# A change to a kernel

A Trainium2 kernel in raw Bass. Each change is traced through the code before it is run; then its result is given, and at the end why.

## The inputs

From the reference program:

~~~python
D_MODEL = 1024
BATCH = 1
SEQ = 512
DEPTH = 1
RET_HEADS = 4
RET_QK_DIM = 128
RET_V_DIM = 256
RET_CHUNK = 128
RET_QK_WIDTH = RET_HEADS * RET_QK_DIM
RET_V_WIDTH = RET_HEADS * RET_V_DIM
ROPE_BASE = 10000.0
SGU_GROUPS = 4
SGU_GROUP_DIM = 256
SGU_CHUNK = 128
SGU_WIDTH = SGU_GROUPS * SGU_GROUP_DIM
IN_WIDTHS = (RET_QK_WIDTH, RET_QK_WIDTH, RET_V_WIDTH, RET_V_WIDTH, SGU_WIDTH, SGU_WIDTH, D_MODEL, D_MODEL)
IN_WIDTH = 7168
IN_SPLITS = (512, 1024, 2048, 3072, 4096, 5120, 6144)
PEER_HEADS = 8
PEER_N_KEYS = 128
PEER_N_EXPERTS = PEER_N_KEYS * PEER_N_KEYS
PEER_KEY_DIM = 256
PEER_HALF = PEER_KEY_DIM // 2
PEER_TOPK = 16
PEER_TOKEN_BLOCK = 128
N_MOD = 6
EPS = 1e-6
_first_inputs = first_inputs
_narrow_inputs = first_inputs
DEPTH_2 = 2
CTX_LEN = 256
GRID_W = 64
BLOCK = 128
WINDOW = 128
NEG_INF = -1e30
H_A = 8
HKV_A = 2
G_A = H_A // HKV_A
HD_A = 64
SCALE_A = HD_A ** -0.5
H_B = 8
Q_LORA = 384
KV_LORA = 256
NOPE_B = 64
ROPE_B = 32
V_B = 64
W_C = 512
def setup_inputs(seed=0):
    out = dict(first_inputs(seed))
    for name, value in second_inputs(seed + 1).items():
        if name != "x":
            out[name + "_2"] = value
    return out
def setup_inputs(seed=0):
    import zlib
    import numpy as np
    out = dict(_drawn_inputs(seed))
    spreads = {}
    factors = {'c_2': 2.751,
     'ctx_2': 42.282,
     'c_ctx_2': 41.87,
     'b_mod_2': 8.0,
     'g_pre_2': 8.0,
     'g_post_2': 8.0,
     'sink_2': 8.0,
     'g_qa_2': 64.0,
     'w_qb_2': 37.139,
     'g_kva_2': 64.0,
     'w_kvb_2': 36.604,
     'conv_w_2': 2.753}
    for name, (base, spread) in spreads.items():
        noise = np.random.default_rng([zlib.crc32(name.encode()), seed]).standard_normal(out[name].shape)
        drawn = base * np.exp(spread * noise) if base else spread * noise
        out[name] = jnp.asarray(drawn.astype(out[name].dtype))
    for name, factor in factors.items():
        out[name] = (out[name] * factor).astype(out[name].dtype)
    return out
~~~

## The kernel

This version passes the check below. Parts that the changes do not touch are left out, as marked.

~~~python
import numpy as np
import concourse.bass as bass
from concourse import mybir
from contextlib import ExitStack
P = 128
D = 1024
T = 512
C = 256
A = T + C
KD = D // P
TX, TA = T // P, A // P
EPS = 1e-6
RET_H, RET_DK, RET_DV = 4, 128, 256
# ... lines 14 to 17 left out
HA, HDA, HB, NOPE, ROPE, VB = 8, 64, 8, 64, 32, 64
# ... lines 19 to 24 left out
RING = 8
QUAD, QUADS = 32, 4
# ... lines 27 to 29 left out
KEY_FIRST = (4, 0, 1, 2, 3)
# ... lines 31 to 41 left out
ROWS = 4
# ... lines 43 to 82 left out
        self.jobs, self.by_key, self.ranks = [], {}, {"A": 0, "V": 0}
# ... lines 84 to 86 left out
    def chunk(self, key, what, split=True):
# ... lines 88 to 98 left out
    def job(self, key, owner, frees=(), bank=None):
        j = Job()
        j.key, j.owner, j.fill, j.rank = key, owner, len(self.jobs), self.ranks[owner]
        j.bank = j.fill % RING if bank is None else bank
        j.before = self.in_bank.get(j.bank)
# ... lines 104 to 107 left out
        assert key not in self.by_key
        self.by_key[key] = j
# ... lines 110 to 124 left out
def make_plan():
    p = Plan()
    def lin(key, what, owner, n, cols=("x",)):
# ... lines 128 to 131 left out
    def rows(key, what, owner, beside, means=False):
# ... lines 133 to 172 left out
    for name, at in (("g_ret", 2048), ("u", 3072)):
# ... lines 174 to 183 left out
    for gate, at, name in (("gate_a", 5120, "ret_out"), ("gate_b", 6144, "sgu_out")):
# ... lines 185 to 226 left out
    for l in range(LAYERS):
        upd = l < LAYERS - 1
        xc = ("x", "c") if upd else ("x",)
# ... lines 230 to 418 left out
class Counts:
    def __init__(self, eng, plan):
        self.eng, self.plan = eng, plan
# ... lines 422 to 425 left out
    def inc(self, sem):
        self.made[sem.name] = self.made.get(sem.name, 0) + 1
        self.last = sem
        return 1
    def own(self):
        return self.last, self.at(self.last, self.made[self.last.name])
# ... lines 432 to 436 left out
    def reading(self, sem, key):
        return self.at(sem, self.plan.by_key[key].rank + 1)
# ... lines 439 to 442 left out
        return (v_used, self.plan.summing[c]) if c in self.plan.summing else (filled, self.plan.free[c])
def build(nc, plan, d, out):
# ... lines 445 to 453 left out
    with ctx:
        def sb(name, shape, dt=f32):
            return ctx.enter_context(nc.sbuf_tensor(name, shape, dt))
# ... lines 457 to 485 left out
        bank = [ctx.enter_context(nc.psum_tensor(f"bank{b}", [P, 512], f32)) for b in range(RING)]
        def sem(name):
            return ctx.enter_context(nc.semaphore(name))
        filled = sem("filled")
        act_read, dve_read = sem("act_read"), sem("dve_read")
        act_step, dve_step = sem("act_step"), sem("dve_step")
# ... lines 492 to 515 left out
        keys_ready = sem("keys_ready")
        turned = sem("turned")
# ... lines 518 to 532 left out
        qk_ready, kx_ready = sem("qk_ready"), sem("kx_ready")
# ... lines 534 to 555 left out
        R1, G1 = place("R1", F0 + 16384, 3, T), place("G1", F0 + 17920, 2, T)
# ... lines 557 to 567 left out
        cosR, sinR = tab[:, 0:T], tab[:, T:2 * T]
        decay = tab[:, 2 * T:6 * T].rearrange("p (h t) -> p h t", h=RET_H)
# ... lines 570 to 579 left out
        cv, ca, cb, kk1, kk2, gg, cpos, cpa = (
# ... lines 581 to 590 left out
        rows = place("rows", X0, ROWS, D)
# ... lines 592 to 606 left out
        R4 = place("R4", B0, 3, T)
# ... lines 608 to 625 left out
        SG, SG2 = place("SG", B0 + 19200, 2, A), place("SG2", B0 + 6144, 2, A)
# ... lines 627 to 636 left out
        cosA, sinA, cosB, sinB = (tab[:, k * T:(k + 1) * T] for k in range(4))
# ... lines 638 to 654 left out
        def _(sp):
# ... lines 656 to 700 left out
            sp.dma_start(tab[:, 0:2 * T], d["tab1"][:, 0:2 * T]).then_inc(tab_loaded, 16)
# ... lines 702 to 784 left out
        def _(pe):
# ... lines 786 to 939 left out
            first = by_tile([(("qk", f), ("qk", f), slice(0, T)) for f in range(2)], H1)
# ... lines 941 to 963 left out
            pe.wait_ge(keys_ready, k.next(keys_ready))
# ... lines 965 to 970 left out
            def means():
                pe.wait_ge(act_read, k.reading(act_read, ("y", RET_H - 1, 1)))
# ... lines 973 to 975 left out
            pe.wait_ge(ysq_ready, k.next(ysq_ready, 2 * RET_H))
# ... lines 977 to 982 left out
            for name in ("g_ret", "u"):
                for f in range(8):
                    linear((name, f, "x"), (name, f), H1, slice(0, T))
                    if name == "g_ret" and f == 1:
                        pe.wait_ge(var_ready, k.next(var_ready))
                        for h in range(RET_H):
# ... lines 989 to 1056 left out
            sums = [plan.by_key[("V", dd)] for dd in range(KD)]
            for c in range(NK):
                wh, wl = halves(("V", c))
                pe.wait_ge(t_split, k.next(t_split))
                for dd in V_ORDER:
# ... lines 1062 to 1066 left out
                    for n, (a, r) in enumerate(pairs):
                        mm = nc.tensor.matmul(bank[sums[dd].bank][:, 0:TN], a, r, start=c == 0 and n == 0,
# ... lines 1069 to 1071 left out
            for dd in V_ORDER:
                nc.tensor.transpose(bank[sums[dd].bank][:, TN:T], acc[:, 0, dd * P:(dd + 1) * P], consts["ident"][:, :])\
                    .then_inc(filled, 1)
            def first_sums():
                q = T // QUADS
                both = [plan.by_key[key] for key in (("pre", 0, "x"), ("final",))]
# ... lines 1078 to 1080 left out
                bp, bf = (bank[job.bank] for job in both)
# ... lines 1082 to 1095 left out
            for l in range(LAYERS):
                upd = l < LAYERS - 1
                xc = ("x", "c") if upd else ("x",)
# ... lines 1099 to 1129 left out
                def queries_a():
                    for f in KEY_FIRST:
                        for c in xc:
                            linear(("qa", l, f, c), ("qa", l, f), H2[c], own_cols(c))
                def values_a():
                    for c in xc:
                        linear(("va", l, c), ("va", l), H2[c], own_cols(c))
                def values_out():
                    pe.wait_ge(act_read, k.reading(act_read, ("va", l, xc[-1])))
# ... lines 1139 to 1155 left out
                def attend_a():
                    us = units("A", l)
                    n = len(us) // 2
                    for i in range(n + 2):
                        if i < n and us[2 * i][1] == 0:
                            pe.wait_ge(qk_ready, k.next(qk_ready, 1 if i else 2))
# ... lines 1162 to 1181 left out
                            pe.wait_ge(act_read, k.reading(act_read, ("T", "A", l, 2 * j + 1, 1 if len(tiles) > 4 else 0)
                                                           if j else ("vat", l, "c")))
# ... lines 1184 to 1190 left out
                def project(h):
# ... lines 1192 to 1194 left out
                    for c in xc:
# ... lines 1196 to 1201 left out
                def attend_b():
                    us = units("B", l)
                    n = len(us) // 2
                    for i in range(n + 2):
                        if i < n and us[2 * i][1] == 0:
# ... lines 1207 to 1209 left out
                            if h + 1 < HB:
                                project(h + 1)
                            pe.wait_ge(qk_ready, k.next(qk_ready))
# ... lines 1213 to 1226 left out
                            pe.wait_ge(act_read, k.reading(act_read, ("T", "B", l, 2 * j + 1, 1 if len(tiles) > 4 else 0)))
# ... lines 1228 to 1234 left out
                def z_gate(b, f):
                    for c in xc:
                        linear((("z", b, l), f, c), (("z", b, l), f), H2[c], own_cols(c))
                def branch(b):
                    for f in range(2, 4):
                        z_gate(b, f)
                    for f in range(4):
                        pe.wait_ge(inv_ready, k.next(inv_ready))
                        for c in xc:
# ... lines 1244 to 1249 left out
                def merge(b):
                    def gate(f):
                        for c in xc:
                            linear(("gate", b, l, f, c), ("gate", b, l, f), H2[c], own_cols(c))
                    gate(0)
                    for f in range(8):
# ... lines 1256 to 1259 left out
                        wh, wl = (w.rearrange("p a b -> p (a b)").rearrange("p (k n) -> p k n", k=4)
                                  for w in halves(("br", b, l, f // 2)))
                        f0 = (f % 2) * P
                        for c in xc:
# ... lines 1264 to 1267 left out
                            product(("br", b, l, f, c), slice(0, T if c == "x" else C), pairs)
# ... lines 1269 to 1272 left out
                for f in range(QL):
                    for c in xc if f else ("x",):
# ... lines 1275 to 1294 left out
                for f in range(4):
                    for name in ("cc", "uc", "bc", "zc"):
                        for c in xc:
# ... lines 1298 to 1334 left out
                if upd:
                    post_sums("x")
                    pe.wait_ge(ch_ready, k.next(ch_ready, KD))
                    keys_c = in_halves(("qa", l + 1, 4, "c"), ("kac", l + 1), H2["c"], own_cols("c"))
# ... lines 1339 to 1343 left out
        def _(act):
# ... lines 1345 to 1347 left out
            def high(n):
# ... lines 1349 to 1352 left out
                act.activation(WH[:, n % SLOTS, :, :].rearrange("p a b -> p (a b)"),
                               WR[:, c % SLOTS, :, :].rearrange("p a b -> p (a b)"), ACT.Copy)\
                    .then_inc(w_hi, k.inc(w_hi))
            split = [0]
            def ahead(key):
                while split[0] <= min(plan.by_key[key].split, len(plan.splits) - 1):
# ... lines 1359 to 1364 left out
            def filled_at(key):
                ahead(key)
                return k.filling(filled, key)
            def dve_at(key):
                ahead(key)
                return k.reading(dve_read, key)
            def out_of(key, dst, src_cols, func=ACT.Copy, rows=P, **kw):
                act.wait_ge(filled, filled_at(key))
                j = plan.by_key[key]
                assert j.owner == "A" and k.made.get(act_read.name, 0) == j.rank, key
                src = src_cols(bank[j.bank]) if callable(src_cols) else bank[j.bank][0:rows, src_cols]
                act.activation(dst, src, func, **kw).then_inc(act_read, k.inc(act_read))
            def square(src, dst, j, w):
                act.activation(dst[:, j, 0:w], src[:, j, 0:w], ACT.Square).then_inc(sq_ready, k.inc(sq_ready))
            def sqrt_table(n):
                act.activation(warm[:, n:n + 1], epsc[:, 0:1], ACT.Sqrt)
            def root(key, r_, w, n):
                out_of(key, r_[:, 0:w // QUADS], slice(0, w // QUADS), ACT.Sqrt,
                       scale=QUAD * QUAD / n, bias=epsq[:, 0:1])
            def spread_norm(key, r_, w):
                q = w // QUADS
                for g in SPREAD[:2]:
                    out_of((*key, "to", g), r_[:, g * q:(g + 1) * q], slice(0, q))
            def shift(x, hi, scale, bias):
                for j in range(KD):
                    act.wait_ge(xr_ready, k.next(xr_ready))
                    act.activation(x[:, j, 0:T], x[:, j, 0:T], ACT.Identity,
                                   scale=scale(j), bias=bias(j)).then_inc(act_step, k.inc(act_step))
                    act.wait_ge(*k.own())
                    act.activation(hi[:, j, :], x[:, j, 0:T], ACT.Copy).then_inc(t_hi, k.inc(t_hi))
# ... lines 1395 to 1402 left out
            def high_tile(dst, src):
                act.activation(dst, src, ACT.Copy).then_inc(t_hi, k.inc(t_hi))
# ... lines 1405 to 1414 left out
            def vectors(j):
                if j >= 2:
                    act.wait_ge(filled, filled_at(("folded", j - 2)))
                out_of(("vectors", j), mrow[:, j % 2, :], slice(0, 256))
# ... lines 1419 to 1427 left out
                vectors(j)
                shifted(j - 1)
                if j == KD - 2:
                    high(LOOK)
                    split[0] = LOOK + 1
            shifted(KD - 1)
            act.wait_ge(cond_loaded, 16)
            act.activation(cond[:, :], cond[:, :], ACT.Silu).then_inc(cond_ready, k.inc(cond_ready))
            dma(tab[:, 2 * T:3072], d["tab1"][:, 2 * T:3072]).then_inc(decay_loaded, 16)
# ... lines 1437 to 1446 stand in the diff
            for h in range(RET_H):
                for e in range(2):
                    out_of(("y", h, e), yT1[:, 2 * h + e, :], slice(0, T))
            act.wait_ge(dve_read, dve_at(("s", RET_H - 1, TX - 1)))
            dma(tab[:, 0:2 * D], d["conds"][:, :]).then_inc(conds_loaded, 16)
            for pair in range(4):
                if pair == 1:
                    act.wait_ge(conds_loaded, 16)
                    act.activation(tab[:, 0:2 * D], tab[:, 0:2 * D], ACT.Silu).then_inc(cond_ready, k.inc(cond_ready))
                for t in range(TX):
                    out_of(("sv", pair, t), SV[:, t, pair * 256:(pair + 1) * 256], slice(0, 256), ACT.Gelu)
                if pair == 2:
                    for f in range(2 * RET_H):
                        act.wait_ge(dve_read, dve_at(("mean", f // 2)))
# ... lines 1461 to 1463 left out
            out_of(("var",), ST[:, 0, 0, :], slice(0, T), ACT.Sqrt, scale=QUAD * QUAD / RET_DV, bias=epsq[:, 0:1])
            for f in range(8):
                if f >= 2:
                    act.wait_ge(g_used, k.next(g_used))
                out_of(("g_ret", f, "x"), G1[:, f % 2, :], slice(0, T), ACT.Silu)
            for f in range(8):
                out_of(("u", f, "x"), uT[:, f, :], slice(0, T), ACT.Gelu)
# ... lines 1471 to 1475 left out
            for f in range(8):
                if f >= 2:
                    act.wait_ge(dve_read, dve_at(("ret_out", f - 2, "x")))
                out_of(("gate_a", f, "x"), G1[:, f % 2, :], slice(0, T), ACT.Sigmoid)
            act.wait_ge(filled, filled_at(("ret_out", 7, "x")))
            for f in range(8):
                high_tile(uh[:, f, :], uT[:, f, :])
            for f in range(10):
                if f < 8:
                    act.wait_ge(dve_read, dve_at((("sgu_out", f - 2) if f >= 2 else ("ret_out", f + 6)) + ("x",)))
                    out_of(("gate_b", f, "x"), G1[:, f % 2, :], slice(0, T), ACT.Sigmoid)
# ... lines 1487 to 1493 left out
            for f in range(8):
                act.wait_ge(dve_read, dve_at(("w_out", f, "x")))
# ... lines 1496 to 1507 left out
            for f in range(17):
                for g in (0, 1) if f == 0 else (f + 1,) if f < 15 else ():
                    if g >= 2:
                        act.wait_ge(filled, filled_at(("sc", g - 2)))
                    out_of(("pq", g), Q2[:, g % 2, :], slice(0, T))
                if f == 2:
                    spread_norm(("ctx",), rt[:, T:A], C)
                if f == 0:
                    for half in range(2):
                        out_of(("ht", half), hT[:, half * 512:(half + 1) * 512], slice(0, 512))
                if f:
                    out_of(("sc", f - 1), S2[:, :, f - 1, :], lambda b: b[:, :].rearrange("p (t n) -> p t n", t=TX))
# ... lines 1520 to 1525 left out
            def hot_weights(tt, q):
                n = tt * (P // 4) + q
                act.wait_ge(hot_keys, n + 1)
                for t in range(4):
                    c = 4 * q + t
                    hot = hotA[:, n % HOTS, t, :]
                    act.activation(hot, hot, ACT.Copy, scale=KT[:, tt % 2, 2, c:c + 1]).then_inc(hot_a, k.inc(hot_a))
            def gates_out(tt, q):
# ... lines 1534 to 1538 left out
                out_of(("g", tt, q), Gs[:, sl, :, (n % 4) * 4:(n % 4) * 4 + 4].rearrange("p k t -> p t k"),
# ... lines 1540 to 1545 left out
            for b in range(NK):
# ... lines 1547 to 1553 left out
                out_of(("U", b), geU[:, b % 2, :], slice(0, TN), ACT.Gelu)
# ... lines 1555 to 1584 left out
            dma(tab[:, 0:4 * T + 3 * P], d["tab2"][:, :]).then_inc(tab2_loaded, 16)
            act.wait_ge(filled, k.filling(filled, ("V", KD - 1)))
            dma(X2[:, 0:4, T:A], d["ctx"][:, 0:4, :]).then_inc(rest_loaded, 16)
            for j in V_ORDER:
                act.wait_ge(dve_read, dve_at(("V", j)))
                square(X2, X2W, j, T)
            for l in range(LAYERS):
                upd = l < LAYERS - 1
                xc = ("x", "c") if upd else ("x",)
                w = A if upd else T
                def latent(key, f, c):
                    out_of(((key, l), f, c), LAT[:, f + (QL if key == "latkv" else 0), xcols(c)], own_cols(c))
                def rows_kept(tiles):
                    for j in tiles:
                        out_of(("xrow", j), XR[:, :, j * P:(j + 1) * P], lambda b: b[:, :].rearrange("p (t n) -> p t n", t=TX))
                if l == 0:
                    latent("latkv", 0, "c")
                    out_of(("pre", l, "x"), rt[:, 0:T // QUADS], slice(0, T // QUADS), ACT.Sqrt,
                           scale=QUAD * QUAD / D, bias=epsx[:, 0:1])
                    root(("final",), rk, T, D)
                    latent("latkv", 1, "c")
                else:
                    for j in range(KD):
                        act.wait_ge(res_ready, k.next(res_ready))
                        square(X2, X2W, j, T)
                        if j == 1:
                            out_of(("qa", l, 4, "c"), kc, slice(0, C))
# ... lines 1612 to 1619 left out
                        if j == 7:
                            out_of(("krb", l, "c"), KR[0:QKB, 0, T:A], slice(0, C), rows=QKB)
                    root(("pre", l, "x"), rt, T, D)
                    rows_kept(LATE_ROWS[2])
                spread_norm(("pre", l, "x"), rt, T)
                for j in range(KD):
                    if l and j == 2:
                        out_of(("va", l, "c"), vc, slice(0, C))
# ... lines 1628 to 1638 stand in the diff
                    if j >= 2:
                        act.wait_ge(filled, filled_at(("Y", kind, l, j - 2)))
                    for s in range(2):
                        u = 2 * j + s
                        tiles = us[u][3] - us[u][2] + 2
                        for part in range(2):
                            t0, t1 = 4 * part, min(tiles, 4 * part + 4)
                            if t1 > t0:
                                out_of(("T", kind, l, u, part),
                                       PT[kind][j % 2][:, s, t0:t1, :].rearrange("p a b -> p (a b)"),
                                       slice(0, (t1 - t0) * P))
                def softmax_row(kind, us, u):
                    h, qb, lo, hi = us[u]
                    row = Srow[kind][u % 4][:, 0:(hi - lo) * P + C]
                    act.wait_ge(dve_read, dve_at(("S", kind, l, u, 1)))
                    act.activation(row, row, ACT.Exp, scale=-1.0, bias=least[:, qb, h:h + 1],
                                   accum_out=total[:, qb, h:h + 1]).then_inc(p_ready, k.inc(p_ready))
                def attend_a():
                    us = units("A", l)
                    n = len(us) // 2
                    for i in range(n + 2):
# ... lines 1660 to 1663 left out
                        if i == 1:
                            for c in xc:
                                out_of(("va", l, c), vT[:, 0, xcols(c)], slice(0, T if c == "x" else C))
                            rows_out("A", us, 0)
                            out_of(("vat", l, "x"), vA[:, 0:TX, :], lambda b: b[:, :].rearrange("p (t n) -> p t n", t=TX))
                            out_of(("vat", l, "c"), vA[:, TX:TA, :], lambda b: b[:, 0:C].rearrange("p (t n) -> p t n", t=2))
                        if i == n:
# ... lines 1671 to 1673 left out
                            act.wait_ge(filled, filled_at(("Y", "A", l, n - 2)))
# ... lines 1675 to 1678 left out
                def project(h):
                    if h >= 2:
                        us = units("B", l)
                        old = max(n for n, u in enumerate(us) if u[0] == h - 2)
                        act.wait_ge(filled, filled_at(("S", "B", l, old, 1)))
                    elif h == 0:
                        act.wait_ge(kx_ready, k.next(kx_ready))
                    if upd:
                        out_of(("hq", l, h, "c"), QH[0:QKB, h % 2, T:A], slice(0, C), rows=QKB)
                    for c in ("x", "c") if h % 2 == 0 else ():
                        n_ = T if c == "x" else C
                        act.wait_ge(filled, filled_at(("hk", l, h, c)))
                        act.activation(keys_of(h + 1)[0:NOPE, xcols(c)],
                                       bank[plan.by_key[("hk", l, h, c)].bank][NOPE:2 * NOPE, 0:n_], ACT.Copy)\
                            .then_inc(act_step, k.inc(act_step))
                        act.wait_ge(*k.own())
                        out_of(("hk", l, h, c), keys_of(h)[0:NOPE, xcols(c)], slice(0, n_), rows=NOPE)
                    act.activation(keys_of(h)[NOPE:QKB, :], KR[NOPE:QKB, 0, :], ACT.Copy).then_inc(kr_ready, k.inc(kr_ready))
                def attend_b():
                    us = units("B", l)
                    n = len(us) // 2
                    for i in range(n + 2):
                        if i < n and us[2 * i][1] == 0:
                            if us[2 * i][0] == 0:
                                project(0)
                            if us[2 * i][0] + 1 < HB:
# ... lines 1705 to 1711 left out
                        if i == n:
                            act.wait_ge(filled, filled_at(("Y", "B", l, n - 2)))
# ... lines 1714 to 1717 left out
                def z_gate(b, f):
                    for c in xc:
                        out_of((("z", b, l), f, c), yT[:, f, xcols(c)], slice(0, T if c == "x" else C), ACT.Silu)
                def branch(b):
                    for f in range(2, 4):
                        z_gate(b, f)
                    for f in range(4):
                        act.wait_ge(dve_read, dve_at(("yt", b, l, f, xc[-1])))
                        high_tile(y2h[:, f, 0:w], yT[:, f, 0:w])
                    merge(b)
                def merge(b):
                    for f in range(8):
                        if f >= 2:
                            act.wait_ge(dve_read, dve_at(("br", b, l, f - 2, xc[-1])))
                        for c in xc:
                            out_of(("gate", b, l, f, c), SG[:, f % 2, xcols(c)], slice(0, T if c == "x" else C),
# ... lines 1734 to 1742 left out
                if l == 0:
                    out_of(("krb", l, "c"), KR[0:QKB, 0, T:A], slice(0, C), rows=QKB)
# ... lines 1745 to 1755 left out
                for f in range(QL):
                    for c in xc if f else ("x",):
# ... lines 1758 to 1764 left out
                for t in range(TA):
                    out_of(("vb", l, t), vB[:, t, :], slice(0, 512))
# ... lines 1767 to 1775 left out
                for f in range(5):
                    if f < 4:
                        if f >= 2:
                            act.wait_ge(c_ready, k.at(c_ready, 4 * l + f - 1))
                        for c in xc:
                            out_of(("cc", l, f, c), C1[:, f % 2, xcols(c)], slice(0, T if c == "x" else C))
                        for c in xc:
                            out_of(("zc", l, f, c), C2[:, f % 2, xcols(c)], slice(0, T if c == "x" else C), ACT.Silu)
# ... lines 1784 to 1786 left out
                if not upd:
                    for half in range(2):
                        out_of(("postrow", half), post_row[:, half * 512:(half + 1) * 512], slice(0, 512))
# ... lines 1790 to 1792 left out
                act.wait_ge(filled, filled_at(("gate", 2, l, 7, xc[-1])))
                for f in range(8):
                    ahead(("br", 2, l, f, xc[-1]))
# ... lines 1796 to 1801 left out
                def projected(key, f, c, last):
                    n_ = T if c == "x" else C
                    act.wait_ge(filled, filled_at(key))
                    act.activation(OS[:, f, xcols(c)], bank[plan.by_key[key].bank][:, 0:n_], ACT.Square)\
                        .then_inc(sq_ready if last else os_ready, k.inc(sq_ready if last else os_ready))
                    out_of(key, OF[:, f, xcols(c)], slice(0, n_), ACT.Identity,
                           scale=post[:, l, 0 if c == "x" else 1, f:f + 1])
# ... lines 1809 to 1815 left out
                for pair in range(4) if not upd else ():
                    for t in range(TX):
                        key = (("wo", l), pair, t)
                        act.wait_ge(filled, filled_at(key))
                        act.activation(squared[:, pair, t, :], bank[plan.by_key[key].bank][:, 0:256], ACT.Square,
# ... lines 1821 to 1824 left out
                        if pair == 3:
# ... lines 1826 to 1829 left out
                            act.activation(rootq[:, t:t + 1], sumq[:, pair, t:t + 1], ACT.Sqrt, scale=1.0 / D,
# ... lines 1831 to 1855 left out
        def _(dve):
# ... lines 1857 to 1894 left out
            def ahead(key):
                while split[0] <= min(plan.by_key[key].split, len(plan.splits) - 1):
# ... lines 1897 to 1905 left out
            def bank_of(key):
                ahead(key)
                dve.wait_ge(filled, k.filling(filled, key))
                j = plan.by_key[key]
                assert j.owner == "V" and k.made.get(dve_read.name, 0) == j.rank, key
                return bank[j.bank]
            def low_tile(dst, src, hi):
                dve.wait_ge(t_hi, k.next(t_hi))
                v.tensor_tensor(dst, src, hi.bitcast(f32), ALU.subtract).then_inc(t_split, k.inc(t_split))
# ... lines 1915 to 1932 left out
            def spread_norm(key, r_, w):
                q = w // QUADS
                for g in SPREAD[2:]:
                    v.tensor_copy(r_[:, g * q:(g + 1) * q], bank_of((*key, "to", g))[:, 0:q])\
                        .then_inc(dve_read, k.inc(dve_read))
                dve.wait_ge(*k.own())
                dve.wait_ge(act_read, act_at((*key, "to", SPREAD[1])))
# ... lines 1940 to 1992 left out
                shifted_low(j - 1)
                modulated(j)
                if j == KD - 2:
                    low(LOOK)
                    split[0] = LOOK + 1
            shifted_low(KD - 1)
            dve.wait_ge(small_loaded, k.at(small_loaded, 16 * len(CONSTS)))
            dve.wait_ge(tab_loaded, k.at(tab_loaded, 16))
# ... lines 2001 to 2012 stand in the diff
                for jt in range(TX):
                    if h >= 2:
                        dve.wait_ge(filled, k.filling(filled, ("y", h - 2, 1)))
                    b = bank_of(("s", h, jt))
                    v.tensor_tensor(ST[:, h % 2, jt, jt * P:T], b[:, 0:T - jt * P], decay[:, h, 0:T - jt * P],
                                    ALU.mult).then_inc(dve_read, k.inc(dve_read))
            for h in range(RET_H):
                b = bank_of(("mean", h))
# ... lines 2021 to 2030 left out
            for t in range(TX):
                done = ln_row if t == TX - 1 else dve_step
                v.bn_aggr(mv[:, t, :], stats[:, t, :, :].rearrange("p a b -> p (a b)")).then_inc(done, k.inc(done))
# ... lines 2034 to 2048 left out
            for h in range(RET_H):
                b = bank_of(("spread", h))
                for e in range(2):
                    f = 2 * h + e
                    done = dve_read if e else dve_step
                    v1(yT1[:, f, :], yT1[:, f, :], V("retg", f), b[:, :], ALU.mult, ALU.mult).then_inc(done, k.inc(done))
            normed_y = k.own()
            dve.wait_ge(*scaled_rows)
            for f in range(8):
# ... lines 2058 to 2062 left out
                v.tensor_tensor(yT1[:, f, :], yT1[:, f, :], G1[:, f % 2, :], ALU.mult).then_inc(g_used, k.inc(g_used))
# ... lines 2064 to 2079 left out
            for f in range(8):
                dve.wait_ge(act_read, act_at(("gate_a", f, "x")))
                v.tensor_tensor(M1[:, f, :], bank_of(("ret_out", f, "x"))[:, :], G1[:, f % 2, :], ALU.mult)\
# ... lines 2083 to 2085 left out
            for f in range(10):
                if f < 8:
                    dve.wait_ge(act_read, act_at(("gate_b", f, "x")))
                    tmp = (rk if f % 2 else rt)[:, 0:T]
                    v.tensor_tensor(tmp, bank_of(("sgu_out", f, "x"))[:, :], G1[:, f % 2, :], ALU.mult)\
                        .then_inc(dve_read, k.inc(dve_read))
                    dve.wait_ge(*k.own())
                    v.tensor_tensor(M1[:, f, :], M1[:, f, :], tmp, ALU.add).then_inc(gated, k.inc(gated))
# ... lines 2094 to 2148 left out
            def choose(tt):
# ... lines 2150 to 2199 left out
                yield v.tensor_copy(ca, cpa.bitcast(u32)).then_inc(dve_step, k.inc(dve_step))
# ... lines 2201 to 2205 left out
                yield v.tensor_copy(cb, cpa.bitcast(u32)).then_inc(dve_step, k.inc(dve_step))
                dve.wait_ge(*k.own())
                yield v1(cb, cb, float(4 - NC1 // 4), ca, ALU.add, ALU.subtract).then_inc(dve_step, k.inc(dve_step))
# ... lines 2209 to 2211 left out
                yield v.tensor_tensor(cb, cb, kk2, ALU.mult).then_inc(dve_step, k.inc(dve_step))
                yield v.tensor_copy(kk1, cpa.bitcast(u32)).then_inc(dve_step, k.inc(dve_step))
                dve.wait_ge(*k.own())
                yield v.tensor_tensor(ca, ca, cb, ALU.add).then_inc(dve_step, k.inc(dve_step))
# ... lines 2216 to 2219 left out
                yield v.tensor_copy(cb, cpos.bitcast(u32)).then_inc(dve_step, k.inc(dve_step))
                dve.wait_ge(*k.own())
                yield v.tensor_tensor(cb, cb, kk1, ALU.subtract).then_inc(dve_step, k.inc(dve_step))
# ... lines 2223 to 2226 left out
                for s, pos, dst in ((0, ca, kk1), (1, cb, kk2)):
# ... lines 2228 to 2238 left out
                    yield v.tensor_reduce(dst.rearrange("p h j -> p (h j)"), work, AX, ALU.add)\
# ... lines 2240 to 2242 left out
            def gates(done):
# ... lines 2244 to 2248 left out
                v.tensor_tensor(gg, gg, gsum[:, 0, 8:16].unsqueeze(2).to_broadcast([P, PH, PK]), ALU.mult)\
                    .then_inc(done, k.inc(done))
# ... lines 2251 to 2257 left out
            def dot(i):
                r = rows[:, i % ROWS, :]
# ... lines 2260 to 2262 left out
            def weighted(i):
                a, r = acc[:, i % 2, :], rows[:, i % ROWS, :]
# ... lines 2265 to 2366 left out
            for l in range(LAYERS):
                upd = l < LAYERS - 1
                xc = ("x", "c") if upd else ("x",)
# ... lines 2370 to 2377 left out
                if l == 0:
                    inverted(("final",), rk, T)
                    spread_norm(("final",), rk, T)
                    for f in range(8):
                        v1(X2[:, f, 0:T], X2[:, f, 0:T], V("final", f), rk[:, 0:T], ALU.mult, ALU.mult)\
                            .then_inc(res_ready, k.inc(res_ready))
                def queries_a():
                    for i, f in enumerate(KEY_FIRST):
# ... lines 2386 to 2397 stand in the diff
                    us = units("A", l)
                    n = len(us) // 2
                    for i in range(n + 2):
                        if 2 <= i < n:
                            u = 2 * i - 3
                            dve.wait_ge(filled, k.filling(filled, ("T", "A", l, u, 1 if us[u][3] - us[u][2] > 2 else 0)))
                        for u, part in scores_of(us, 2 * i, 2 * i + 1) if i < n else ():
                            h, qb, lo, hi = us[u]
                            nl = (hi - lo) * P
# ... lines 2407 to 2435 left out
                def project(h):
# ... lines 2437 to 2449 left out
                    v.tensor_tensor(q_, q_, t_[NOPE:QKB, 0:T], ALU.add)\
                        .then_inc(qk_ready, k.inc(qk_ready))
                def attend_b():
                    us = units("B", l)
                    n = len(us) // 2
                    for i in range(n + 2):
                        if i < n and us[2 * i][1] == 0:
                            if us[2 * i][0] == 0:
                                project(0)
                            if us[2 * i][0] + 1 < HB:
# ... lines 2460 to 2477 left out
                        if i >= 2:
                            h = us[2 * (i - 2)][0]
                            b = bank_of(("Y", "B", l, i - 2))
                            for s in range(2):
                                qb = us[2 * (i - 2) + s][1]
                                done = dve_read if s else dve_step
                                v.tensor_copy(YT[VB * (h % 2):VB * (h % 2 + 1), h // 2, qb * P:(qb + 1) * P],
                                              b[VB * s:VB * (s + 1), 0:P]).then_inc(done, k.inc(done))
# ... lines 2486 to 2490 left out
                def merge(b):
                    for f in range(8):
# ... lines 2493 to 2495 left out
                        for j in LOWS[f] if b == 2 else ():
                            sum_low(xc[-1], j)
                        for c in xc:
                            n_ = T if c == "x" else C
                            dve.wait_ge(act_read, act_at(("gate", b, l, f, c)))
                            s_ = SG[:, f % 2, xcols(c)]
                            p_ = bank_of(("br", b, l, f, c))[:, 0:n_]
# ... lines 2503 to 2505 left out
                            else:
# ... lines 2507 to 2509 left out
                                done = dve_step if b < 2 else gated if c == "x" else gated_c
                                v.tensor_tensor(m_, m_, t_, ALU.add).then_inc(done, k.inc(done))
# ... lines 2512 to 2516 left out
                def branch(b):
# ... lines 2518 to 2520 left out
                    for f in range(4):
                        dve.wait_ge(act_read, act_at((("z", b, l), f, xc[-1])))
# ... lines 2523 to 2525 left out
                        for c in xc:
# ... lines 2527 to 2549 left out
                for j in range(QL):
                    v1(LAT[:, j, 0:w], LAT[:, j, 0:w], V(f"qa{l}", j), rt[:, 0:w], ALU.mult, ALU.mult)\
# ... lines 2552 to 2559 left out
                for f in range(4):
# ... lines 2561 to 2585 left out
                    for c, _, n_ in spans:
                        dve.wait_ge(act_read, act_at(("zc", l, f, c)))
                        done = c_ready if c == xc[-1] else dve_step
                        v.tensor_tensor(y[:, xcols(c)], y[:, xcols(c)], C2[:, f % 2, xcols(c)], ALU.mult)\
                            .then_inc(done, k.inc(done))
# ... lines 2591 to 2594 left out
                for f in range(6, 8):
                    sum_low(xc[-1], f)
                def squares_added(key, f, c):
                    ahead(key)
                    if 1 <= f < KD - 1:
                        dve.wait_ge(os_ready, k.next(os_ready, 2 if f == 1 else 1))
                        done = os_summed if f == KD - 2 else dve_step
                        if f > 1:
                            dve.wait_ge(*added[c])
                        v.tensor_tensor(OS[:, 0, xcols(c)], OS[:, 0, xcols(c)], OS[:, f, xcols(c)], ALU.add)\
                            .then_inc(done, k.inc(done))
                        added[c] = k.own()
                def residual(f, c, done):
# ... lines 2608 to 2610 left out
                    v.tensor_tensor(X2[:, f, xcols(c)], X2[:, f, xcols(c)], OF[:, f, xcols(c)], ALU.add)\
                        .then_inc(done, k.inc(done))
# ... lines 2613 to 2675 left out
def lay_chunk(what, a):
# ... lines 2677 to 2683 left out
        at = rest[0] + rest[1] * P
        return tiles_of(a[kind][0][:, at:at + P])
    if kind == "in2":
        at = rest[1] + (rest[2] * P if len(rest) > 2 else 0)
        return tiles_of(a["w_in_2"][rest[0]][:, at:at + P])
    if kind == "qa":
# ... lines 2690 to 2692 left out
        return tiles_of(np.concatenate([w[:, h * HDA:(h + 1) * HDA] for h in (f, f + 4)], axis=1))
    if kind == "za":
        w, f = a["w_in_2"][rest[0]][:, IN_AT["za"]:], rest[1]
        return tiles_of(np.concatenate([w[:, h * HDA:(h + 1) * HDA] for h in (f, f + 4)], axis=1))
    if kind == "U":
        return tiles_of(a["peer_u"][0][rest[0] * P:(rest[0] + 1) * P].T)
    if kind == "br":
# ... lines 2700 to 2706 left out
    if kind == "krb":
# ... lines 2708 to 2710 left out
        out[:, :, QKB:P] = np.roll(out[:, :, NOPE:QKB], ROPE // 2, axis=2)
        return out.reshape(P, KD * P)
    if kind == "vb":
        w = a["w_kvb_2"][rest[0]].reshape(KVL * P, HB, NOPE + VB)[:, :, NOPE:]
        return tiles_of(w.reshape(KVL * P, HB * VB))
    if kind == "hb":
# ... lines 2717 to 2719 left out
        out[:, 0:QL * P] = tiles_of(np.concatenate([w, np.roll(w[:, NOPE:], ROPE // 2, axis=1)], axis=1))
        if h % 2 == 0:
            w = np.concatenate([a["w_kvb_2"][l][:, g * (NOPE + VB):g * (NOPE + VB) + NOPE] for g in (h, h + 1)], axis=1)
# ... lines 2723 to 2726 left out
    return v.reshape(-1, P).T
def shape_constants():
    f = np.float32
    consts = np.concatenate([np.eye(P, dtype=f), np.tile(np.arange(P, dtype=f), (P, 1))], axis=1)
    pos = np.arange(T, dtype=f)
    inv = (f(10000.0) ** (-np.arange(64, dtype=f) * f(2.0) / f(128))).astype(f)
    ang = (pos[:, None] * inv[None, :]).astype(f)
    cos, sin = np.cos(ang).astype(f).T, np.sin(ang).astype(f).T
# ... lines 2735 to 2741 stand in the diff
        iv = (f(10000.0) ** (-np.arange(0, ax, 2, dtype=f) / f(ax))).astype(f)
        an = np.concatenate([row[:, None] * iv, c[:, None] * iv], axis=-1).astype(f)
        return np.cos(an).astype(f).T, np.sin(an).astype(f).T
    ca, sa = axial(HDA)
    cb, sb_ = axial(ROPE)
    one, zero = np.ones((NOPE, T), f), np.zeros((NOPE, T), f)
# ... lines 2748 to 2754 stand in the diff
    import concourse.bacc as bacc
    from concourse.bass_utils import run_bass_kernel_spmd
    a = {n: np.asarray(v) for n, v in inputs.items()}
    plan = make_plan()
    weights = np.empty((len(plan.row_of), P, KD * P), np.float32)
    for n, row in plan.row_of.items():
        weights[row] = lay_chunk(plan.chunks[n], a)
    parts = [columns(a["b_ada"][0]), columns(a["b_mod_2"][0]), columns(a["b_mod_2"][1]),
# ... lines 2763 to 2771 left out
    consts, tab1, tab2 = shape_constants()
    def spread(v):
        return np.tile(v.reshape(1, -1), (P, 1))
    arrays = {
        "cond": spread(a["c"][0]), "conds": spread(np.concatenate([a["c_2"][0], a["c_ctx_2"]])),
        "wvec": np.stack([tiles_of(np.concatenate([ada[:, at:at + P] for at in (j * P, D + j * P)], axis=1))
                          for j in range(KD)]),
        "weights": weights, "vec": np.concatenate(parts, axis=1), "consts": consts, "tab1": tab1, "tab2": tab2,
# ... lines 2780 to 2794 left out
~~~

## The check

Each version is built for the chip and then run in the instruction-level simulator with its race detector on. The run must end, and the outputs must be finite and agree with the reference within bounds. A version can fail by a data race, a semaphore race, a deadlock, NaN or inf, wrong values, a read of memory that it has not written, or a refusal by the build. The simulator fills memory that was never written with NaN and refuses most reads of bytes that still belong to an earlier tile. The race detector takes semaphore waits and drains, with what follows from them, as order. Queue order serves between TensorE's matmuls and transposes, except in the row-tile case below; on another engine it does not order a compute instruction's write after an earlier compute instruction's read, whatever the distance. It also counts as data races, when nothing orders them, two engines on one PSUM bank and 32-partition quadrant, reads included; two matmuls from different row tiles of one tiling mode into one bank and quadrant; and two Pool instructions in which different Q7 cores both read or both write the same 16 partitions, the cores being counted from each operand's start partition. A wait on an engine's compute instruction covers its earlier compute instructions. Most reads of SBUF or PSUM bytes last written under another tensor's name are refused, padding included.

## Change 1, to the kernel above

~~~diff
--- before.py
+++ after.py
@@ -1437,10 +1437,15 @@
             for dst, src in ((bs, "bs"), (ws.rearrange("p g t -> p (g t)"), "ws"), (lng[:, :], "lng"), (lnb[:, :], "lnb")):
                 dma(dst, d[src][:, :]).then_inc(sgu_loaded, 16)
             for f in range(8):
-                if f >= 3:
+                if f >= 2:
                     ahead(("qk", f - 1))
-                    act.wait_ge(turned, f - 2)
-                out_of(("qk", f), R1[:, f % 3, :], slice(0, T), scale=1.0 if f < 4 else RET_DK ** -0.5)
+                    act.wait_ge(turned, f - 1)
+                by = 1.0 if f < 4 else RET_DK ** -0.5
+                act.wait_ge(filled, filled_at(("qk", f)))
+                b = bank[plan.by_key[("qk", f)].bank]
+                act.activation(R1[:, f % 2, :], b[:, :], ACT.Copy, scale=by).then_inc(act_step, k.inc(act_step))
+                act.activation(G1[0:64, f % 2, :], b[64:P, :], ACT.Copy, scale=by).then_inc(act_step, k.inc(act_step))
+                out_of(("qk", f), G1[64:P, f % 2, :], slice(0, T), rows=64, scale=by)
             for pair in range(4):
                 for t in range(TX):
                     out_of(("v", pair, t), Vr[:, t, pair * 256:(pair + 1) * 256], slice(0, 256))
@@ -1628,11 +1633,21 @@
                     shift_x(l, j)
                 def queries_a():
                     for i, f in enumerate(KEY_FIRST):
-                        if i >= 3:
+                        if i >= 2:
                             ahead(("qa", l, KEY_FIRST[i - 1], xc[-1]))
-                            act.wait_ge(turned, RET_H * 2 + 5 * l + i - 2)
+                            act.wait_ge(qk_ready, (HB + len(KEY_FIRST)) * l + HB + i - 1)
                         dst = qA[:, f, :] if f < 4 else kA[:, 0, :]
-                        out_of(("qa", l, f, "x"), R4[:, i % 3, :], slice(0, T))
+                        if i < 2:
+                            act.wait_ge(dve_read, dve_at(("br", 1, l, 6 + i, xc[-1])))
+                        key = ("qa", l, f, "x")
+                        act.wait_ge(filled, filled_at(key))
+                        b, turn = bank[plan.by_key[key].bank], SG[:, i % 2, 0:T]
+                        act.activation(R4[:, i % 2, :], b[:, :], ACT.Copy).then_inc(act_step, k.inc(act_step))
+                        for at in (0, 64):
+                            act.activation(turn[at:at + 32, :], b[at + 32:at + 64, :], ACT.Copy)\
+                                .then_inc(act_step, k.inc(act_step))
+                        act.activation(turn[96:P, :], b[64:96, :], ACT.Copy).then_inc(act_step, k.inc(act_step))
+                        out_of(key, turn[32:64, :], slice(0, T), rows=32)
                         if upd:
                             out_of(("qa", l, f, "c"), dst[:, T:A], slice(0, C))
                 def rows_out(kind, us, j):
@@ -2001,12 +2016,10 @@
             for f in range(8):
                 dst = qT[:, f, :] if f < 4 else kT[:, f - 4, :]
                 dve.wait_ge(act_read, act_at(("qk", f)))
-                v.tensor_tensor(dst, R1[:, f % 3, :], cosR, ALU.mult).then_inc(dve_step, k.inc(dve_step))
-                for to, of, done in ((0, 64, dve_step), (64, 0, turned)):
-                    v.tensor_tensor(G1[to:to + 64, f % 2, :], R1[of:of + 64, f % 3, :], sinR[of:of + 64, :], ALU.mult)\
-                        .then_inc(done, k.inc(done))
-                dve.wait_ge(*k.own())
-                done = keys_ready if f == 7 else dve_step
+                v.tensor_tensor(dst, R1[:, f % 2, :], cosR, ALU.mult).then_inc(dve_step, k.inc(dve_step))
+                v.tensor_tensor(G1[:, f % 2, :], G1[:, f % 2, :], sinR, ALU.mult).then_inc(dve_step, k.inc(dve_step))
+                dve.wait_ge(*k.own())
+                done = keys_ready if f == 7 else turned
                 v.tensor_tensor(dst, dst, G1[:, f % 2, :], ALU.add).then_inc(done, k.inc(done))
             dve.wait_ge(decay_loaded, 16)
             for h in range(RET_H):
@@ -2386,12 +2399,9 @@
                         dst = qA[:, f, :] if f < 4 else kA[:, 0, :]
                         tmp = SG[:, i % 2, 0:T]
                         dve.wait_ge(act_read, act_at(("qa", l, f, "x")))
-                        v.tensor_tensor(dst[:, 0:T], R4[:, i % 3, :], cosA, ALU.mult)\
+                        v.tensor_tensor(dst[:, 0:T], R4[:, i % 2, :], cosA, ALU.mult)\
                             .then_inc(dve_step, k.inc(dve_step))
-                        for to, of in ((0, 32), (32, 0), (64, 96), (96, 64)):
-                            done = turned if to == 96 else dve_step
-                            v.tensor_tensor(tmp[to:to + 32, :], R4[of:of + 32, i % 3, :], sinA[of:of + 32, :],
-                                            ALU.mult).then_inc(done, k.inc(done))
+                        v.tensor_tensor(tmp, tmp, sinA, ALU.mult).then_inc(dve_step, k.inc(dve_step))
                         dve.wait_ge(*k.own())
                         v.tensor_tensor(dst[:, 0:T], dst[:, 0:T], tmp, ALU.add).then_inc(qk_ready, k.inc(qk_ready))
                 def attend_a():
@@ -2735,7 +2745,7 @@
     gamma = 1.0 - 2.0 ** (-5.0 - np.arange(RET_H, dtype=np.float64))
     diff = np.arange(T)[None, :] - np.arange(P)[:, None]
     decay = [np.where(diff >= 0, g ** np.maximum(diff, 0), 0.0).astype(f) for g in gamma]
-    tab1 = np.concatenate([np.tile(cos, (2, 1)), np.concatenate([sin, -sin])] + decay, axis=1)
+    tab1 = np.concatenate([np.tile(cos, (2, 1)), np.concatenate([-sin, sin])] + decay, axis=1)
     def axial(rot):
         row, c = np.repeat(np.arange(T // 64, dtype=f), 64), np.tile(np.arange(64, dtype=f), T // 64)
         ax = rot // 2
@@ -2748,7 +2758,7 @@
     pad = np.zeros((P - QKB, T), f)
     i, j = np.arange(P)[:, None], np.arange(3 * P)[None, :]
     band = np.where(np.abs(j - (i + P)) <= P, 0.0, MASKED).astype(f)
-    tab2 = np.concatenate([np.tile(ca, (4, 1)), np.tile(np.concatenate([sa, -sa]), (2, 1)), np.concatenate([one, cb, cb, pad]),
+    tab2 = np.concatenate([np.tile(ca, (4, 1)), np.tile(np.concatenate([-sa, sa]), (2, 1)), np.concatenate([one, cb, cb, pad]),
                            np.concatenate([zero, pad, -sb_, sb_]), band], axis=1)
     return consts, tab1, tab2
 def kernel(**inputs):
~~~

### Trace

1. The hunks in order.
- ACT, `qk` loop: ring of `R1` goes from 3 slots to 2. The wait becomes `turned >= f - 1` from f = 2. Three activations per f now fill `R1[:, f % 2, :]`, `G1[0:64, f % 2, :]` and `G1[64:P, f % 2, :]`. Two of them bump `act_step`, the third `act_read`.
- ACT, `queries_a`: ring of `R4` goes from 3 to 2. The wait moves from `turned` to `qk_ready`, and a new wait on `dve_read` of `("br", 1, l, 6 + i, xc[-1])` is added for i < 2. Five activations fill `R4[:, i % 2, :]` and four 32-row strips of `SG[:, i % 2, 0:T]`.
- DVE, `qk` loop: two half multiplies become one in-place multiply of `G1`, and `turned` moves to the final add (for f < 7).
- DVE, `queries_a`: four strip multiplies become one in-place multiply of `tmp`, and the `turned` increment goes.
- `tab1`, `tab2`: signs of the sine halves swapped.

2. Arithmetic of the first rotation. Before, `G1[0:64] = R1[64:128] * sinR[64:128]`, with `sinR[64:128] = -sin`. After, `G1[0:64]` holds `b[64:P]`, scaled by `by`, and is multiplied by `sinR[0:64]`, which is now `-sin`. The upper half holds `b[0:64]` (`out_of` with `rows=64` reads `bank[j.bank][0:rows, src_cols]`), multiplied by `sinR[64:128] = sin`, as before. The scale `by` reaches all three copies. The products are equal.

3. Arithmetic of the second rotation. `turn[0:32] <- b[32:64]`, `turn[64:96] <- b[96:128]` from the loop over 0 and 64, `turn[96:128] <- b[64:96]`, and `turn[32:64] <- bank[0:32]` by `rows=32`. All 128 rows are covered, each from its partner. The old factor for target 0 was `sinA[32:64] = -sa`; the new one is `sinA[0:32] = -sa`. For target 32 the old factor was `sinA[0:32] = sa` and the new one is `sinA[32:64] = sa`. The second 64 rows repeat this. No other printed line reads `sinR` or `sinA`; `sinB` has its own columns, which are unchanged.

4. Legality. The activations read PSUM and write SBUF, starting at partitions 0, 32, 64 or 96, with 32, 64 or 128 rows. The unchanged `hk` code already moves PSUM rows 64:128 to rows 0:64 with ACT. The Trainium skill lets ScalarE read PSUM in any dtype at element alignment. The merged DVE multiplies have both SBUF inputs starting at partition 0, so the different-quadrant pairs of the old form are gone.

5. Is `R1`/`G1` overwritten while DVE still reads it? For f = 0 and 1 there is no wait and the slots differ. For f = 2, ACT needs `turned >= 1`, raised by the add of f = 0, which is the last reader of `G1[:, 0]`; the add follows `dve.wait_ge(*k.own())` on the in-place multiply, and that wait covers the earlier read of `R1`. For f = 4, `turned >= 3` means the add of f = 2. For f = 7, `turned >= 6` means the add of f = 5. The adds of f = 0 to 6 bump `turned` 7 times, so 6 is reachable. The add of f = 7 bumps `keys_ready` once, as before, and PE's wait on it covers the earlier adds.

6. Does DVE read before ACT has filled all three pieces? It waits on `act_at(("qk", f))`. Only the last of the three activations bumps `act_read`, and a wait on an engine's compute instruction covers its earlier compute instructions. The same increment releases the bank to PE, so the early copies are also finished by then. The `out_of` assert on rank still holds, because only one `act_read` increment is made per key.

7. Could the shorter ring deadlock? At f, ACT runs `ahead(("qk", f - 1))` and then needs DVE's item f - 2. Of ACT's work in this loop, that item needs `act_read` of f - 2, already issued, and at most the high halves of the weight splits up to that key; ACT has issued the high halves past it. At f = 2 this is item 0; at f = 7 it is item 5. No cycle is formed. The extra `filled` wait repeats the same value, in the same form as the `hk` code.

8. `G1` before and after. Its first writer is now ACT at f = 0, behind `filled_at(("qk", 0))`, the same gate as the neighbouring `R1`. The reuses of the F0 area before that are left out, so an earlier occupant of exactly these bytes cannot be ruled out from the lines shown. Afterwards `g_ret` 0 and 1 write `G1`. PE issues them behind its `keys_ready` wait, so `filled` carries the order from the DVE reads of f = 6 and 7.

9. `queries_a`, reuse of slots. ACT waits `qk_ready >= 13 * l + 8 + i - 1`. Suspicion: are there 8 increments per layer before the queries? `project(h)` makes one printed increment at its end, for 8 heads, and PE takes one per head. `queries_a` makes 5, and PE takes 2, then 1 three times. The total is 13. With B before A, l = 0, i = 2 gives 9, which is the add of query 0. i = 4 gives 11, the add of query 2. l = 1, i = 2 gives 22 = 13 + 9. Each add completes after both reads of its slots. Only DVE's printed lines bump `qk_ready`, so there is one ordered source of increments.

10. The call order of B before A is in left-out lines. The new `("br", 1, ...)` wait and the constant both depend on it. If A ran first, the wait would never be met. Nothing printed contradicts B first: the latent, `krb` and `vb` work is the first printed branch work after the definitions.

11. `SG` is now written by ACT and was written by DVE. Its last earlier readers are the DVE gate multiplies of `merge(1)`: f = 6 uses `SG[:, 0]` and f = 7 uses `SG[:, 1]`. ACT waits on `dve_read` of br 6 before slot 0 and br 7 before slot 1, each at `xc[-1]`, which covers x and c. ACT itself issued those gates earlier, and `dve_at` runs `ahead` for the br keys, so DVE can reach them. After the queries, `merge(0)` writes `SG` again. The chain from DVE's adds through `qk_ready`, PE's scores and `filled` precedes that.

12. In-place `tmp`: multiply, `dve.wait_ge(*k.own())`, then add. That is ordered. DVE's entry wait on `act_read` of `("qa", l, f, "x")` is bumped by the last strip and covers the other four activations. For the stall at i, ACT has run `ahead` for `KEY_FIRST[i - 1]`, and DVE's item i - 2 needs less, so the wait ends.

13. Other users of the touched semaphores. All printed waits on `turned` are moved or recounted. `act_step` gains 2 per `qk` item and 4 per query, counted through `k.inc`, and the printed waits on it are by `k.own()`. A raw-count waiter in a left-out line is not visible.

14. Weighing. Arithmetic, coverage of rows, ring reuse and progress all close. The riskiest new access is ACT writing `SG` in `queries_a`; the line that closes it is `act.wait_ge(dve_read, dve_at(("br", 1, l, 6 + i, xc[-1])))`. What remains is the unseen branch order and earlier tenants of `G1`. The forecast is a pass.

Verdict before the run: it passes the check (chance of passing: 82 in 100).

### Result

The version passed the check. It also gave the right result on a Trainium2 chip.

## Why change 1 passed

A near version failed with a data race:

~~~text
RaceCondition: Single-core race (core 0)
WRITE(SG_155) without proper synchronization with prior op READ(SG_155) which is DVE instruction #2395, but this WRITE is only synchronized with DVE instructions through #2393.
Prior Instruction I-35049 : DVE TensorTensor wait:S[filled]>=728 out=[dt.float32@M4_149_set+4608:[[6144, 128], [1, 512]]] in=[dt.float32@bank7_set:[[512, 128], [1, 512]], dt.float32@SG_155_set:[[1536, 128], [1, 512]]] op=AluOpType.mult  update:S[dve_read]++1
Current Instruction I-28282 : ACT Activation out=[dt.float32@SG_155_set:[[1536, 32], [1, 512]]] in=[dt.float32@bank3_set+16384:[[512, 32], [1, 512]], 0, 1, 0] func=ActivationFunctionType.Copy  update:S[act_step]++1
~~~

From that version to this one:

~~~diff
--- before.py
+++ after.py
@@ -1638,4 +1638,6 @@
                             act.wait_ge(qk_ready, (HB + len(KEY_FIRST)) * l + HB + i - 1)
                         dst = qA[:, f, :] if f < 4 else kA[:, 0, :]
+                        if i < 2:
+                            act.wait_ge(dve_read, dve_at(("br", 1, l, 6 + i, xc[-1])))
                         key = ("qa", l, f, "x")
                         act.wait_ge(filled, filled_at(key))
~~~

The place most likely to break was `SG` in `queries_a`. ACT now writes `turn = SG[:, i % 2, 0:T]`, where DVE wrote it before. The last earlier readers are DVE's gate multiplies in `merge(1)`, whose input is `SG[:, f % 2, xcols(c)]`. Slots 0 and 1 are last read at f = 6 and f = 7.

In the kernel before the change, both these reads and the strip multiplies into `tmp` ran on DVE. DVE's wait on the `("qa", l, f, "x")` read preceded those writes; which wait ordered them after the gate reads is not printed.

The line that holds the new version is `act.wait_ge(dve_read, dve_at(("br", 1, l, 6 + i, xc[-1])))`. Each gate multiply raises `dve_read` on completion, so ACT's first write to each slot follows its last reader. Later trips are covered by the `qk_ready` wait.

The near version lacks only that `if i < 2:` pair. Its message names a DVE TensorTensor that multiplies `bank7` by `SG` and updates `dve_read`, which has the form of the gate multiply. The writer is an ACT Copy of 32 partitions of `bank3` into `SG`, which fits the first strip. ACT was synchronized with DVE only through #2393, and the read is #2395. The deciding rule, from the check and the message, is that an engine's write needs a semaphore path from an earlier read of the same bytes by another engine.

The trace in hindsight. Step 11 decided it: it names the `merge(1)` reads of both `SG` slots and the wait that closes them, which is the pair of lines the near version lacks. The counts hold: 13 per layer, 9 and 11 in layer 0, 22 in layer 1, and 7 increments of `turned` against a largest wait of 6. Steps 8, 10 and 13 rested on left-out lines: earlier tenants of `G1`, the branch order, and raw waits on `act_step`. The pass settles the first two for this version: no race was reported on `G1`, and the waits were met. It also shows that no hidden waiter on `act_step` broke. One remark in step 4 is false and does not affect the outcome: the old multiplies read `R1[of:of + 64, ...]` with `sinR[of:of + 64, :]`, and `R4[of:of + 32, ...]` with `sinA[of:of + 32, :]`, so their two SBUF inputs already started in the same quadrant; only the output started in another.

To carry over. When the writer of a reused scratch buffer moves from one engine to another, find the last reader of each slot under the buffer's earlier use and check that the new writer waits on a semaphore that this reader or a later compute instruction of its engine raises, directly or through a chain of other engines' waits.
